# A change to a kernel

A Trainium2 kernel in raw Bass. Each change is traced through the code before it is run; then its result is given, and at the end why.

## The inputs

From the reference program:

~~~python
D_MODEL = 1024
BATCH = 1
SEQ = 2048
DEPTH = 1
GRID_W = 64
HEAD_DIM = 64
N_Q_HEADS = 8
N_KV_HEADS = 2
Q_PER_KV = N_Q_HEADS // N_KV_HEADS
ATTN_WIDTH = N_Q_HEADS * HEAD_DIM
KV_WIDTH = N_KV_HEADS * HEAD_DIM
N_FOURIER_GROUPS = 4
FOURIER_GROUP_DIM = 128
FOURIER_WIDTH = N_FOURIER_GROUPS * FOURIER_GROUP_DIM
IN_WIDTH = ATTN_WIDTH + 2 * KV_WIDTH + FOURIER_WIDTH + 2 * D_MODEL
ROPE_THETA = 10000.0
ROPE_PAIRS_PER_AXIS = HEAD_DIM // 4
Q_BLOCK = 128
D_FF = 2816
CONV_WIDTH = 3
NORM_EPS = 1e-6
kernel_name = "hybrid_gqa_fnet_convffn_block"
_drawn_inputs = setup_inputs
def setup_inputs(seed: int = 0) -> dict:
    key = jax.random.key(seed)
    ks = jax.random.split(key, 19)
    L = DEPTH
    def nrm(k, shape, scale):
        return jax.random.normal(k, shape, jnp.float32) * scale
    return {
        "x": nrm(ks[0], (BATCH, SEQ, D_MODEL), 1.0),
        "c": nrm(ks[1], (BATCH, D_MODEL), 1.0),
        "w_ada": nrm(ks[2], (L, D_MODEL, 6 * D_MODEL), 0.5 * D_MODEL ** -0.5),
        "b_ada": nrm(ks[3], (L, 6 * D_MODEL), 0.01),
        "mix_pre_g": 1.0 + nrm(ks[4], (L, D_MODEL), 0.02),
        "w_in": nrm(ks[5], (L, D_MODEL, IN_WIDTH), D_MODEL ** -0.5),
        "q_norm_g": 1.0 + nrm(ks[6], (L, HEAD_DIM), 0.02),
        "k_norm_g": 1.0 + nrm(ks[7], (L, HEAD_DIM), 0.02),
        "b_gate": nrm(ks[8], (L, 2 * D_MODEL), 0.01),
        "w_attn_branch": nrm(ks[9], (L, ATTN_WIDTH, D_MODEL), ATTN_WIDTH ** -0.5),
        "w_fourier_branch": nrm(ks[10], (L, FOURIER_WIDTH, D_MODEL), FOURIER_WIDTH ** -0.5),
        "w_out": nrm(ks[11], (L, D_MODEL, D_MODEL), D_MODEL ** -0.5),
        "mix_post_g": 1.0 + nrm(ks[12], (L, D_MODEL), 0.02),
        "ffn_pre_g": 1.0 + nrm(ks[13], (L, D_MODEL), 0.02),
        "w_up": nrm(ks[14], (L, D_MODEL, 2 * D_FF), D_MODEL ** -0.5),
        "conv_w": nrm(ks[15], (L, CONV_WIDTH, 2 * D_FF), CONV_WIDTH ** -0.5),
        "conv_b": nrm(ks[16], (L, 2 * D_FF), 0.01),
        "w_down": nrm(ks[17], (L, D_FF, D_MODEL), D_FF ** -0.5),
        "ffn_post_g": 1.0 + nrm(ks[18], (L, D_MODEL), 0.02),
    }
def setup_inputs(seed=0):
    import zlib
    import numpy as np
    out = dict(_drawn_inputs(seed))
    spreads = {}
    factors = {'b_ada': 3.787,
     'mix_pre_g': 8.0,
     'q_norm_g': 8.0,
     'k_norm_g': 8.0,
     'b_gate': 38.752,
     'mix_post_g': 8.0,
     'ffn_pre_g': 19.392,
     'conv_b': 40.302,
     'ffn_post_g': 33.136}
    for name, (base, spread) in spreads.items():
        noise = np.random.default_rng([zlib.crc32(name.encode()), seed]).standard_normal(out[name].shape)
        drawn = base * np.exp(spread * noise) if base else spread * noise
        out[name] = __import__('jax').numpy.asarray(drawn.astype(out[name].dtype))
    for name, factor in factors.items():
        out[name] = (out[name] * factor).astype(out[name].dtype)
    return out
~~~

## The kernel

This version passes the check below. Parts that the changes do not touch are left out, as marked.

~~~python
import math
from contextlib import ExitStack
import numpy as np
import concourse.bass as bass
from concourse import mybir
F32 = mybir.dt.float32
F32R = mybir.dt.float32r
ALU = mybir.AluOpType
ACT = mybir.ActivationFunctionType
AX = mybir.AxisListType
P = 128
D = 1024
S = 2048
KD = D // P
NT = S // P
BLK = 512
NB = S // BLK
HD = 64
NH = 8
NQC = NH * HD // P
NKV = 2
NG = 4
# ... lines 23 to 25 left out
HALF = S // 2
# ... lines 27 to 31 left out
class Res:
    def __init__(self, nc, tag):
        self.nc, self.tag, self.ctx, self.sem_nums = nc, tag, ExitStack(), []
# ... lines 35 to 38 left out
    def sb(self, name, shape, dt=F32):
        return self.ctx.enter_context(self.nc.sbuf_tensor(f"{self.tag}_{name}", shape, dt))
    def row_sb(self, name, shape, dt=F32):
# ... lines 42 to 46 left out
    def ps(self, name, shape, dt=F32):
        return self.ctx.enter_context(self.nc.psum_tensor(f"{self.tag}_{name}", shape, dt))
    def sem(self, name):
        handle = self.ctx.enter_context(self.nc.semaphore(f"{self.tag}_{name}"))
        self.sem_nums.append(handle.num)
        return handle
# ... lines 53 to 56 left out
def product3(pe, out, w_hi, w_lo, x_hi, x_lo, first, last):
    pe.matmul(out, w_hi, x_hi, start=first, stop=False)
    pe.matmul(out, w_hi, x_lo, start=False, stop=False)
    return pe.matmul(out, w_lo, x_hi, start=False, stop=last)
class Ada:
# ... lines 62 to 65 left out
    def __init__(self, r, c_act, w_ada, b_cols, b_ada, pre_g, post_g, ones, mod, gate_rows, first_w, slots, acc, rows,
                 ps_col, ps_row):
        self.c_act, self.w_ada, self.b_cols, self.b_ada = c_act, w_ada, b_cols, b_ada
        self.pre_g, self.post_g, self.ones, self.mod, self.gate_rows = pre_g, post_g, ones, mod, gate_rows
        self.first_w, self.slots, self.acc, self.rows = first_w, slots, acc, rows
        self.ps_col, self.ps_row = ps_col, ps_row
        self.bias = r.sb("ada_bias", [P, 6 * KD])
        self.gains = r.sb("ada_gains", [P, 2, KD])
        self.col = r.sb("ada_col", [P, KD])
        self.s_small, self.s_out = r.sem("ada_small"), r.sem("ada_stored")
        self.s_row = [r.sem(f"ada_rows_loaded{g}") for g in range(2)]
        self.s_pair = [r.sem(f"ada_first{i}") for i in range(KD)]
        self.s_w = [r.sem(f"ada_w{i}") for i in range(2)]
        self.s_acc, self.s_sum, self.s_fin = r.sem("ada_summed"), r.sem("ada_over_partitions"), r.sem("ada_steps")
# ... lines 80 to 82 left out
    def load_first(self, sp, i, first, last):
        at = self.PARTS[i] * D
        for k in range(first, last, 2):
            n = KD * i + k
            src = self.w_ada[k:k + 2, :, at:at + D].rearrange("k p d -> p k d")
# ... lines 88 to 90 left out
        at = self.PARTS[self.FIRST + i] * D
# ... lines 92 to 128 left out
    def finish(self, dve, i):
# ... lines 130 to 144 left out
        dst = self.mod[:, 2 * j + 1, :] if kind == "shift" else self.col[:]
# ... lines 146 to 153 left out
def first_phase(nc, x_d, ident_d, ident, ones, c_d, c_act, w_f, w_z, w_st0, h_hi, h_lo, h_at, f_d, ada_args):
    TB = BLK // P
    RING = 4
# ... lines 157 to 161 left out
    with Res(nc, "first") as r:
# ... lines 163 to 175 left out
        early = raw_lo[:].rearrange("p k (a d) -> p (k a) d", d=D)
# ... lines 177 to 180 left out
        rows = [(x[:, 1 + 2 * g, :], x[:, 2 + 2 * g, :]) for g in range(2)]
        ada = Ada(r, c_act, *ada_args, first_w, lambda u: w_ada[:, u, :], accs, rows, ps_col,
                  lambda g, n: ps[:, 2 * g + n, :])
        w_st = [w_st0[:].rearrange("p k m -> p (k m)"), w_ada[:, 0, :], w_ada[:, 1, :], out[:].rearrange("p a f -> p (a f)")]
        s_x = [r.sem(f"x{i}") for i in range(XS)]
        s_x1 = [r.sem(f"x_second{i}") for i in range(TB)]
        s_w = [r.sem(f"w{i}") for i in range(KD // 2)]
# ... lines 188 to 205 left out
        with r.block() as block:
# ... lines 207 to 247 left out
            def _(act):
# ... lines 249 to 258 left out
                def unit(b, k):
                    cols = slice(b * BLK, (b + 1) * BLK)
                    act.wait_ge(s_tr, KD * b + k + 1)
                    scale, shift = ada.mod[:, 0, k:k + 1], ada.mod[:, 1, k:k + 1]
                    src = ps[:, k % RING, :]
# ... lines 264 to 302 left out
            def _(dve):
# ... lines 304 to 316 left out
                def low(b, k):
                    cols = slice(b * BLK, (b + 1) * BLK)
                    dve.wait_ge(s_hi, KD * b + k + 1)
                    if b == 0 and k in ON_DVE:
                        dve.wait_ge(s_fd, ON_DVE.index(k) + 1)
                    dve.tensor_tensor(h_lo[:, k, cols], raw_lo[:, k, cols], h_hi[:, k, cols], ALU.subtract).then_inc(s_lo, 1)
# ... lines 323 to 366 left out
            def _(pe):
# ... lines 368 to 377 left out
                def products(t, k):
                    cols = slice(t * P, (t + 1) * P)
                    if k == 0 and t >= FB:
                        pe.wait_ge(s_ev, t - FB + 1)
                    pe.wait_ge(s_lo, t // TB * KD + k + 1)
                    m = product3(pe, ps_f[:, t % FB, :], h_hi[:, k, cols], h_lo[:, k, cols], w_hi[:, k, :], w_lo[:, k, :],
                                 k == 0, k == KD - 1)
                    if k == KD - 1:
                        m.then_inc(s_mm, 1)
# ... lines 387 to 420 left out
def proj_phase(nc, w_z, w_st0, hT_hi, hT_lo, b_gate, qk_g, rope_cos, rope_sin, head_mean_d, ident, f_d, qk_d, gates_d,
# ... lines 422 to 430 left out
    with Res(nc, "proj") as r:
        w_st = [w_st0, r.sb("w_st1", [P, KD, P])]
# ... lines 433 to 451 left out
        ps_a, ps_b = (r.ps(f"ps{i}", [P, 2, BLK]) for i in range(2))
# ... lines 453 to 457 left out
        s_w = [r.sem(f"w_loaded{i}") for i in range(2)]
# ... lines 459 to 468 left out
        s_st = [r.pool_dma_sem(f"rotated_stored{n}") for n in range(NB)]
# ... lines 470 to 476 left out
        with r.block() as block:
# ... lines 478 to 686 left out
            def _(dve):
# ... lines 688 to 719 left out
                def split_v(n):
                    src = ps_sw[:, n % 2, :].rearrange("p (t a d) -> p a t d", a=NKV, d=HD)
# ... lines 722 to 753 left out
            def _(pe):
# ... lines 755 to 789 left out
                def max_scores(m):
# ... lines 791 to 803 left out
                    for a in range(2):
                        rows = slice(a * HD, (a + 1) * HD)
# ... lines 806 to 819 left out
def fourier_phase(nc, heads, z_d, t_pos, t_chan, yT_d, used_sems):
    with Res(nc, "fft") as r:
# ... lines 822 to 836 left out
        PIECES = [(0, 3, False), (3, 3, False), (6, 3, False), (1, 4, True), (5, 3, True)]
        NY = len(PIECES)
# ... lines 839 to 844 left out
        with r.block() as block:
# ... lines 846 to 870 left out
            def _(act):
# ... lines 872 to 879 left out
                def copy_y(g, j):
                    kk, m, mirrored = PIECES[j]
# ... lines 882 to 885 left out
                    src = ps_y[:, (NY * g + j) % 4, 0:m * P].rearrange("p (k m) -> p k m", k=m)
                    dst = at[:, kk:kk + m, :]
                    if mirrored:
                        dst = at[:, N1 - kk - m + 1:N1 - kk + 1, :][:, ::-1, ::-1]
# ... lines 890 to 906 left out
            def _(dve):
                def split_table(n, hi, lo, src):
                    dve.tensor_copy(hi, src).then_inc(s_tabs, 1)
                    dve.wait_ge(s_tabs, 2 * n + 1)
                    dve.tensor_tensor(lo, src, hi, ALU.subtract).then_inc(s_tabs, 1)
                def low_part(g, b):
# ... lines 913 to 915 left out
                    dve.tensor_tensor(g_lo[:, g % 2, :, 2 * b:2 * b + m, :].rearrange("p c k m -> p k c m"),
                                      ps_g[:, c % 2, 0:m * 2 * P].rearrange("p (k c m) -> p k c m", k=m, c=2),
                                      g_hi[:, g % 2, :, 2 * b:2 * b + m, :].rearrange("p c k m -> p k c m"),
                                      ALU.subtract).then_inc(s_glo, 1)
# ... lines 920 to 931 left out
            def _(pe):
# ... lines 933 to 949 left out
                def y_products(g, j):
                    kk, m, mirrored = PIECES[j]
# ... lines 952 to 958 left out
                    sine = slice(2 * P, 3 * P) if mirrored else slice(P, 2 * P)
                    at = ps_y[:, n % 4, 0:m * P]
                    product3(pe, at, tc_hi[:, 0:P], tc_lo[:, 0:P], g_hi[:, g % 2, 0, kk:kk + m, :],
                             g_lo[:, g % 2, 0, kk:kk + m, :], True, False)
                    product3(pe, at, tc_hi[:, sine], tc_lo[:, sine], g_hi[:, g % 2, 1, kk:kk + m, :],
# ... lines 964 to 969 stand in the diff
        self.kv = [r.sb(f"kv{a}", [P, 3, S], F32R) for a in range(NKV)]
        self.q1, self.q2 = ([r.sb(f"{n}_0", [P, S], F32R)] for n in ("q1", "q2"))
        self.s_kv = [r.sem(f"kv_loaded{a}") for a in range(NKV)]
        self.s_q = [r.sem(f"q_loaded{i}") for i in range(2)]
        self.s_zero = r.sem("constant_rows")
    def load_kv(self, sp, a):
        rows = slice(a * HD, (a + 1) * HD)
        kv = self.kv[a][:].bitcast(F32)
        for dst, src in ((kv[0:HD, 0, :], self.qk_d[0, NQC, rows, :]), (kv[HD:P, 0, :], self.qk_d[1, NQC, rows, :]),
                         (kv[:, 1, :], self.v_d[a]), (kv[0:HD, 2, :], self.qk_d[0, NQC, rows, :])):
            sp.dma_start(dst, src).then_inc(self.s_kv[a], 16)
    def load_q(self, sp, h):
        u, c, rows = h % 2, h // 2, slice(h % 2 * HD, (h % 2 + 1) * HD)
        q1, q2 = (q[u][:].bitcast(F32) for q in (self.q1, self.q2))
        for dst, src in ((q1[0:HD, :], self.qk_d[0, c, rows, :]), (q1[HD:P, :], self.qk_d[0, c, rows, :]),
                         (q2[0:HD, :], self.qk_d[1, c, rows, :]), (q2[HD:HD + 1, :], self.m_d[h:h + 1, :])):
            sp.dma_start(dst, src).then_inc(self.s_q[u], 16)
    def second_slot(self, r):
        for n, slots in (("q1", self.q1), ("q2", self.q2)):
            slots.append(r.sb(f"{n}_1", [P, S], F32R))
    def zeros_of_q(self, engine, u):
        engine.memset(self.q2[u][HD:P, :].bitcast(F32), 0.0).then_inc(self.s_zero, 1)
    def rows_of_k(self, engine):
        for a in range(NKV):
            engine.memset(self.kv[a][HD:P, 2, :].bitcast(F32), 0.0).then_inc(self.s_zero, 1)
# ... lines 995 to 1001 stand in the diff
    NBLK = NH * NB
    LAG = 4
    LO_LAG = 2
    RING = 8
    SCALE = HD ** -0.5
    with Res(nc, "att") as r:
        heads.second_slot(r)
        kv, q1, q2 = heads.kv, heads.q1, heads.q2
# ... lines 1010 to 1019 left out
        ps_r = r.ps("ps_r", [P, BLK])
        s_s, s_exp, s_hi, s_lo, s_pv = (r.sem(n) for n in ("scores", "exp", "p_hi", "p_lo", "pv"))
        s_add, s_fold, s_ones = r.sem("added"), r.sem("fold_steps"), r.sem("ones_rounded")
# ... lines 1023 to 1028 stand in the diff
        with r.block() as block:
            @block.sync
            def _(sp):
                def store(b):
                    h, qb = divmod(b, NB)
                    cols = slice(qb * BLK, (qb + 1) * BLK)
                    sp.wait_ge(s_oc, b + 1)
                    for half in range(2):
# ... lines 1037 to 1042 stand in the diff
                        if h:
                            sp.wait_ge(s_s, NB * KP * h)
                        else:
# ... lines 1046 to 1054 stand in the diff
                    act.wait_ge(s_s, s + 1)
                    if s >= RING:
                        act.wait_ge(s_lo, s - RING + 1)
                        act.wait_ge(s_add, added(s - RING))
                    act.activation(prob[:, s % RING, :], ps_s[:, s % 3, :], ACT.Exp, scale=SCALE).then_inc(s_exp, 1)
                def hi(s):
                    act.wait_ge(s_exp, s + 1)
                    if s >= LAG:
                        act.wait_ge(s_pv, s - LAG + 1)
                    act.activation(prob_hi[:, s % LAG, :], prob[:, s % RING, :], ACT.Copy).then_inc(s_hi, 1)
                def copies(b):
                    act.wait_ge(s_sum, b + 1)
                    if b >= 2:
                        act.wait_ge(s_rst[b % 2], 16 * (b // 2))
                    act.activation(row[:, b % 2, :], ps_r[0:1, :], ACT.Copy).then_inc(s_rc, 1)
                    act.wait_ge(s_pv, KP * (b + 1))
                    if b >= 2:
                        act.wait_ge(s_st[b % 2], 32 * (b // 2))
                    act.activation(o_sb[:, b % 2, :], ps_o[:], ACT.Copy).then_inc(s_oc, 1)
                def sum_hi(b):
# ... lines 1075 to 1077 left out
                    act.activation(acc_hi[:, b % 2, :], acc[:, b % 2, 0:BLK], ACT.Copy).then_inc(s_fold, 1)
# ... lines 1079 to 1090 left out
            def _(dve):
# ... lines 1092 to 1110 left out
                heads.zeros_of_q(dve, 1)
                dve.tensor_copy(ones_r[:], ones[:]).then_inc(s_ones, 1)
                def sum_lo(b):
                    dve.wait_ge(s_fold, 3 * b + 2)
                    dve.tensor_tensor(acc_lo[:, b % 2, :], acc[:, b % 2, 0:BLK], acc_hi[:, b % 2, :], ALU.subtract)\
                        .then_inc(s_fold, 1)
                for s in range(NS):
                    lo(s)
# ... lines 1119 to 1124 stand in the diff
                def scores(s):
                    b, kp = divmod(s, KP)
                    h, qb = divmod(b, NB)
                    cols = slice(qb * BLK, (qb + 1) * BLK)
                    if s == 0:
                        pe.wait_ge(heads.s_zero, heads.FIRST_ROWS)
                    if s < 2 * NB * KP and b % NB == 0 and kp == 0:
                        pe.wait_ge(heads.s_kv[h], 64)
                    if qb == 0 and kp == 0:
                        pe.wait_ge(heads.s_q[h % 2], 64 * (h // 2 + 1))
# ... lines 1135 to 1142 left out
                def pv(s):
# ... lines 1144 to 1155 left out
                    m.then_inc(s_pv, 1)
# ... lines 1157 to 1180 left out
class Place:
    def __init__(self, nc, tag, at):
        self.nc, self.tag, self.at = nc, tag, at
    def sb(self, name, shape, dt=F32):
        made = self.nc.alloc_sbuf_tensor_at(f"{self.tag}_{name}", shape, dt, offset=self.at)
        size = math.prod(shape[1:]) * (2 if dt == mybir.dt.bfloat16 else 4)
        self.at += (size + 31) // 32 * 32
        assert self.at <= self.nc.sbuf_usable_end, (name, self.at)
        return made
    def row_sb(self, name, shape, dt=F32):
        first = self.at
        made = self.sb(name, shape, dt)
        self.at = first + (self.at - first + ROW - 1) // ROW * ROW
# ... lines 1194 to 1202 stand in the diff
        self.high_at = self.h_at + 2 * KD * HALF * 4
        self.y_at = self.high_at + 2 * KD * BLK * 4
        self.after_y = self.y_at + self.SLOTS * D * 4
        self.y = Place(nc, "second", self.y_at).sb("y", [P, self.SLOTS, D])
        place = Place(nc, "second", self.after_y)
        self.stats = place.sb("stats", [P, 4 * BLK // P])
        self.after_stats = place.at
        place = Place(nc, "second", self.h_at)
        self.h_lo, self.h_hi = (place.sb(n, [P, KD, HALF], F32R) for n in ("h_lo", "h_hi"))
        self.ps_a = r.ps("ps_a", [P, 2, 2, BLK])
        self.ps_b = r.ps("ps_b", [P, 4, BLK])
        self.s_y, self.s_x1 = r.sem("y"), r.sem("x1")
        self.s_x1st = [r.pool_dma_sem(f"x1_stored{j}") for j in range(BLK // P)]
        self.s_h = [r.sem(f"h_loaded{k}") for k in range(KD)]
        self.wu = UpWeights(r, Place(nc, "up", self.w_st_at), w_up)
        self.s_hst = [r.sem(f"h_stored{i}") for i in range(2)]
        self.s_hst_last = [r.sem(f"last_h_stored{i}") for i in range(4)]
        names = ("squares2", "mean2", "root2", "rstd2", "scaled2", "turned2", "full2", "hi2", "lo2")
        (self.s_sq, self.s_mean, self.s_std, self.s_rstd, self.s_xn, self.s_tr, self.s_full, self.s_hi,
         self.s_lo) = (r.sem(n) for n in names)
    def load_h(self, sp, half, k):
        for part, h in enumerate((self.h_hi, self.h_lo)):
            sp.dma_start(h[:, k, :].bitcast(F32), self.h_d[part, k, :, half * HALF:(half + 1) * HALF])\
                .then_inc(self.s_h[k], 16)
class Norm2:
    TB = BLK // P
    def __init__(self, sec, x1, stats, staged, stored, first, junk, banks):
        self.sec, self.x1, self.staged, self.junk, self.banks = sec, x1, staged, junk, banks
        self.stored, self.first, self.slots = stored, KD * first, len(stored)
        self.sums, self.mean, self.std, self.rstd = (stats[:, i * self.TB:(i + 1) * self.TB] for i in range(4))
    def squares(self, act, b, j):
# ... lines 1234 to 1236 left out
        act.activation(self.junk, self.x1[:, j, :], ACT.Square, accum_out=self.sums[:, j:j + 1]).then_inc(s.s_sq, 1)
# ... lines 1238 to 1240 left out
    def rstd_of_rows(self, dve, b):
        s = self.sec
        dve.wait_ge(s.s_sq, self.TB * (b + 1))
        dve.tensor_scalar(self.mean, self.sums, 1.0 / D, EPS, ALU.mult, ALU.add).then_inc(s.s_mean, 1)
        dve.wait_ge(s.s_std, b + 1)
        dve.reciprocal(self.rstd, self.std).then_inc(s.s_rstd, 1)
    def scale_rows_dve(self, dve, b, first, last):
        s = self.sec
        dve.wait_ge(s.s_rstd, b + 1)
        for j in range(first, last):
            dve.wait_ge(s.s_x1st[j], 16 * (b + 1))
            dve.tensor_scalar(self.x1[:, j, :], self.x1[:, j, :], self.rstd[:, j:j + 1], None, ALU.mult).then_inc(s.s_xn, 1)
    def scale_rows_act(self, act, b, first, last):
        s = self.sec
        act.wait_ge(s.s_rstd, b + 1)
        for j in range(first, last):
            act.wait_ge(s.s_x1st[j], 16 * (b + 1))
            act.activation(self.x1[:, j, :], self.x1[:, j, :], ACT.Copy, scale=self.rstd[:, j:j + 1]).then_inc(s.s_xn, 1)
# ... lines 1259 to 1276 left out
        for dst, done in ((full, s.s_full), (hi.bitcast(F32R), s.s_hi)):
            act.activation(dst, self.banks[:, k % 4, :], ACT.Identity, bias=s.shift[:, k:k + 1], scale=s.scale[:, k:k + 1])\
                .then_inc(done, 1)
    def low(self, dve, b, k):
        s = self.sec
        _, _, full, hi = self.slot(b, k)
        dve.wait_ge(s.s_hi, KD * b + k + 1)
        dve.tensor_tensor(full.bitcast(F32R), full, hi.bitcast(F32R), ALU.subtract).then_inc(s.s_lo, 1)
    def store(self, act, b, k):
        s = self.sec
        u, _, full, hi = self.slot(b, k)
        cols = slice(b * BLK, (b + 1) * BLK)
        act.wait_ge(s.s_lo, KD * b + k + 1)
        for part, src in enumerate((hi, full)):
            act.dma_start(s.h_d[part, k, :, cols], src).then_inc(self.stored[u], 16)
def mixing(nc, r, sec, x_d, w_branch, w_out_d, o_d, sums_d, rec_d, yT_d, gates_d, gate_rows, x1_d):
    TB = BLK // P
    KB = NQC
# ... lines 1295 to 1300 stand in the diff
    assert low.at == sec.h_at
    wb_hi, wb_lo = (low.sb(n, [P, 2, KD, P], F32R) for n in ("wb_hi", "wb_lo"))
    st_a, st_b = (low.sb(n, [P, KB, BLK]) for n in ("st_a", "st_b"))
    act_hi, act_lo = (low.sb(n, [P, KD, BLK], F32R) for n in ("act_hi", "act_lo"))
    assert low.at == sec.high_at
    mg_hi, mg_lo = (low.sb(n, [P, KD, BLK], F32R) for n in ("mg_hi", "mg_lo"))
    gate = low.sb("gate", [P, 2, 2, BLK])
# ... lines 1308 to 1314 stand in the diff
    stats = low.sb("stats", [P, 8])
    sums, mean, std, rstd = (stats[:, 2 * i:2 * i + 2] for i in range(4))
    x_staged = x[:].rearrange("p a (c q) -> p (a c) q", q=BLK)
    x1_staged = x1[:, 0:2, :].rearrange("p a (c q) -> p (a c) q", q=BLK)
    ps_b, ps_y = sec.ps_a, sec.ps_b[:].rearrange("p (a c) q -> p a (c q)", a=2)
    norm2 = Norm2(sec, x1, sec.stats[:], x_staged, sec.s_hst, 0, junk[:], sec.ps_b)
    s_w = [r.sem(f"w_loaded{i}") for i in range(2)]
    s_wo = [r.sem(f"w_out_loaded{i}") for i in range(2)]
    s_wohi, s_wolo = r.sem("w_out_hi_made"), r.sem("w_out_lo_made")
# ... lines 1324 to 1330 stand in the diff
    s_sq, s_mean, s_std, s_rstd, s_n1 = (r.sem(n) for n in ("squares", "mean", "root", "rstd", "scaled"))
    def sync(sp):
        def load_w(i):
            if i >= 2:
                sp.wait_ge(s_wlo, i - 1)
            sp.dma_start(w_st[:, i % 2, :], w_branch[i % KD]).then_inc(s_w[i % 2], 16)
        def load_w_out(k):
# ... lines 1338 to 1347 stand in the diff
        def load_rec(b, dst):
            for t in range(2):
                src = rec_d.rearrange("(c t) s -> t c s", t=2)[t:t + 1, :, b * BLK:(b + 1) * BLK]
                sp.dma_start(dst[t * HD:(t + 1) * HD, :, :], src.broadcast_to([HD, KB, BLK])).then_inc(s_rb, 16)
        def load_y(b):
            sp.dma_start(st_b[:], yT_d.rearrange("g c s -> c g s")[:, :, b * BLK:(b + 1) * BLK]).then_inc(s_yt, 16)
# ... lines 1354 to 1371 stand in the diff
                    load_w(KD * (b + 1) + u)
            for j in range(TB):
                n = TB * b + j
# ... lines 1375 to 1377 left out
                    for u in range(2):
                        sp.wait_ge(sec.s_hst[u], 32 * KD // 2 * b)
                if n >= 2:
# ... lines 1381 to 1390 stand in the diff
                    for u in range(2):
                        wu.load(sp, 0, u)
                    sp.wait_ge(s_br, KD * NB)
                    load_h(0, 4)
                if j == 2 and last:
# ... lines 1396 to 1412 stand in the diff
        for n in range(NT):
            pool.wait_ge(s_x1, n + 1)
            pool.dma_start(x1_d[n], x1[:, n % TB, :]).then_inc(s_st[n % TB], 16)
    def scalar(act):
# ... lines 1417 to 1423 stand in the diff
            act.wait_ge(s_mg, 5 * (KD * b + m) + 3)
            if b and m == 0:
                act.wait_ge(s_y, TB * b)
# ... lines 1427 to 1433 stand in the diff
                    act.activation(wo_hi[:, m, :], x[:, m % 2, :], ACT.Copy).then_inc(s_wohi, 1)
                    merged_hi(b, m)
                    continue
# ... lines 1437 to 1451 left out
            for j in range(TB):
# ... lines 1453 to 1459 left out
                act.activation(junk[:], ps_y[:, j % 2, :], ACT.Square, accum_out=sums[:, j % 2:j % 2 + 1])\
                    .then_inc(s_sq, 1)
                act.wait_ge(s_mean, n + 1)
                act.activation(std[:, j % 2:j % 2 + 1], mean[:, j % 2:j % 2 + 1], ACT.Sqrt).then_inc(s_std, 1)
                if j:
# ... lines 1465 to 1470 stand in the diff
        def branch_lo(i):
# ... lines 1472 to 1496 stand in the diff
                dve.wait_ge(s_act, n + 3)
# ... lines 1498 to 1509 stand in the diff
            i = KD * b + m
            n = 5 * i
            dve.wait_ge(s_gate[m % 2], 32 * (i // 2 + 1))
# ... lines 1513 to 1515 left out
            ga, gf = gate[:, m % 2, 0, :], gate[:, m % 2, 1, :]
            dve.tensor_tensor(ga, ps_b[:, m % 2, 0, :], ga, ALU.mult).then_inc(s_mg, 1)
            dve.tensor_tensor(gf, ps_b[:, m % 2, 1, :], gf, ALU.mult).then_inc(s_mg, 1)
            dve.wait_ge(s_mg, n + 2)
            dve.tensor_tensor(ga, ga, gf, ALU.add).then_inc(s_mg, 1)
        def merged_lo(b, m):
            dve.wait_ge(s_mg, 5 * (KD * b + m) + 4)
            dve.tensor_tensor(mg_lo[:, m, :], gate[:, m % 2, 0, :], mg_hi[:, m, :], ALU.subtract).then_inc(s_mg, 1)
# ... lines 1524 to 1533 stand in the diff
                    continue
                if m == 0:
                    norm2.rstd_of_rows(dve, b - 1)
                    norm2.scale_rows_dve(dve, b - 1, 0, 2)
                for k in TURNS.get(m, ()):
                    norm2.low(dve, b - 1, k)
                merged_lo(b, m)
            for j in range(TB):
# ... lines 1542 to 1550 left out
                dve.tensor_scalar(mean[:, u:u + 1], sums[:, u:u + 1], 1.0 / D, EPS, ALU.mult, ALU.add)\
                    .then_inc(s_mean, 1)
                dve.wait_ge(s_std, n + 1)
                dve.reciprocal(rstd[:, u:u + 1], std[:, u:u + 1]).then_inc(s_rstd, 1)
                dve.wait_ge(s_rstd, n + 1)
                if j == 0 and b:
                    dve.wait_ge(sec.s_tr, KD * b)
                dve.scalar_tensor_tensor(x1[:, j, :], ps_y[:, u, :], rstd[:, u:u + 1], g1[:], ALU.mult, ALU.mult)\
                    .then_inc(s_n1, 1)
# ... lines 1560 to 1586 stand in the diff
                        norm2.turn(pe, b - 1, k)
            for j in range(TB):
                n = TB * b + j
                rows = slice(j * P, (j + 1) * P)
# ... lines 1591 to 1594 left out
                for k in range(KD):
                    if j == 0:
                        pe.wait_ge(s_mg, 5 * (KD * b + k + 1))
# ... lines 1598 to 1605 left out
class UpWeights:
    def __init__(self, r, place, w_up):
        self.w_up = w_up
        self.st = place.sb("w_st", [P, 2, D])
        self.w_hi, self.w_lo = (place.sb(n, [P, 2, KD, P], F32R) for n in ("wu_hi", "wu_lo"))
        self.after = place.at
        self.s_w = [r.sem(f"wu_loaded{i}") for i in range(2)]
        self.s_whi, self.s_wlo = r.sem("wu_hi_made"), r.sem("wu_lo_made")
    def load(self, sp, i, j):
        if i:
            sp.wait_ge(self.s_wlo, 2 * i + j - 1)
        sp.dma_start(self.st[:, j, :], self.w_up[2 * (i % NP) + j]).then_inc(self.s_w[j], 16)
    def high_part(self, act, i, j):
        act.wait_ge(self.s_w[j], 16 * i + 16)
        act.activation(self.w_hi[:, j, :, :].rearrange("p k m -> p (k m)"), self.st[:, j, :], ACT.Copy)\
            .then_inc(self.s_whi, 1)
    def low_part(self, dve, i, j):
        dve.wait_ge(self.s_whi, 2 * i + j + 1)
        dve.tensor_tensor(self.w_lo[:, j, :, :].rearrange("p k m -> p (k m)"), self.st[:, j, :],
                          self.w_hi[:, j, :, :].rearrange("p k m -> p (k m)"), ALU.subtract).then_inc(self.s_wlo, 1)
def feeding(nc, r, sec, w_dn, conv, gate_rows, gk_d, x1_d, out_d):
# ... lines 1627 to 1642 left out
    low = Place(nc, "ffn", wu.after)
# ... lines 1644 to 1650 left out
    sums, std, rstd = (low.sb(n, [P, NT]) for n in ("sums", "std", "rstd"))
# ... lines 1652 to 1665 left out
    s_st = r.sem("second_half_stored")
    s_cw, s_wd, s_init, s_g2 = (r.sem(n) for n in ("conv_loaded", "wd_loaded", "init", "g2_loaded"))
    s_whi, s_wlo, s_dhi, s_dlo = wu.s_whi, wu.s_wlo, r.sem("wd_hi_made"), r.sem("wd_lo_made")
    s_up, s_u, s_cs, s_cd, s_ge, s_g, s_ghi, s_glo = (
        r.sem(n) for n in ("up", "u_copied", "conv_steps", "conv", "gelu", "g", "g_hi_made", "g_lo_made"))
    s_gst, s_gk = ([r.sem(f"{n}{v}") for v in range(2)] for n in ("g_stored", "g_loaded"))
    s_dn, s_y, s_sq, s_std, s_rstd, s_n, s_o, s_last = (
        r.sem(n) for n in ("down", "y_added", "squares", "root", "rstd", "scaled", "out", "last_out"))
# ... lines 1674 to 1743 left out
    def scalar(act):
# ... lines 1745 to 1753 left out
        def take_down(i):
            half = half_of(i)
# ... lines 1756 to 2014 left out
def program(nc, x, c, w_ada, b_cols, b_ada, pre_g, post_g, w_f, w_z, b_gate, qk_g, w_branch, w_out, w_up, conv, w_dn,
            t_pos, t_chan, rope_cos, rope_sin, head_mean, ident_d, out, scratch_kind="Internal"):
    def scratch(name, shape, dt=F32):
        return nc.dram_tensor(f"scratch_{name}", shape, dt, kind=scratch_kind).ap()
    gate_rows = scratch("gate_rows", [P, 2, D])
    f_d = scratch("f", [NT, P, FW])
    qk_d = scratch("qk", [2, NQC + 1, P, S])
    gates_d = scratch("gates", [NB, 2 * KD, P, BLK])
    yT_d = scratch("yT", [NG, P, S])
# ... lines 2024 to 2026 left out
    o_d = scratch("o", [2, NH, HD, S])
    sums_d = scratch("sums", [NH, S])
    rec_d = scratch("rec", [NH, S])
    x1_d = scratch("x1", [NT, P, D])
    h_d = scratch("h", [2, KD, P, S])
    gk_d = scratch("gk", [NP, 2, P, P - 1])
    with Res(nc, "keep") as keep:
        ident = keep.sb("ident", [P, P])
        ones = keep.sb("ones", [P, P])
        mod = keep.sb("mod", [P, 4, KD])
        c_act = keep.sb("c_act", [P, KD])
        with Res(nc, "h1") as h1:
            h_at = (nc.sbuf_base + 31) // 32 * 32
            h_hi, h_lo = (h1.sb(n, [P, KD, S], F32R) for n in ("hi", "lo"))
            w_st0 = h1.sb("w_st0", [P, KD, P])
            first_sem = first_phase(nc, x, ident_d, ident, ones, c, c_act, w_f, w_z, w_st0, h_hi, h_lo, h_at, f_d,
                                    (w_ada, b_cols, b_ada, pre_g, post_g, ones, mod, gate_rows))
# ... lines 2044 to 2054 stand in the diff
                second_phase(second, mix, feed)
def tables():
    n2, k2 = np.arange(P)[:, None], np.arange(P)[None, :]
    pos = np.empty((K1, P, 3, P))
    for k1 in range(K1):
        a = 2 * np.pi * ((n2 * (k1 + N1 * k2)) % S) / S
        pos[k1, :, 0], pos[k1, :, 1], pos[k1, :, 2] = np.sin(a), np.cos(a), -np.sin(a)
    a = 2 * np.pi * ((n2 * k2) % P) / P
    chan = np.stack([np.cos(a), np.sin(a), -np.sin(a)], 1) / math.sqrt(S * P)
# ... lines 2064 to 2124 left out
~~~

## The check

Each version is built for the chip and then run in the instruction-level simulator with its race detector on. The run must end, and the outputs must be finite and agree with the reference within bounds. A version can fail by a data race, a semaphore race, a deadlock, NaN or inf, wrong values, a read of memory that it has not written, or a refusal by the build. The simulator fills memory that was never written with NaN and refuses most reads of bytes that still belong to an earlier tile.

## Change 1, to the kernel above

~~~diff
--- before.py
+++ after.py
@@ -964,6 +964,18 @@
                              g_lo[:, g % 2, 1, kk:kk + m, :], False, True).then_inc(s_y, 1)
                 for kind, g, i in steps:
                     (g_products if kind == "G" else y_products)(g, i)
+class Early:
+    SUMS = BLK // (P // NH)
+    def __init__(self, nc, at, q_at, x_at):
+        def sb(name, shape, offset):
+            return nc.alloc_sbuf_tensor_at(f"early_{name}", shape, F32, offset=offset)
+        self.w_st = sb("w_st", [P, 2, D], at)
+        self.o, self.y = sb("o", [P, NQC, BLK], q_at), sb("y", [P, NQC, BLK], q_at + S * 4)
+        self.at, self.x_at = at, x_at
+        self.g1 = sb("g1", [P, D], x_at - D * 4)
+        self.rec = sb("rec", [P, NQC, BLK], x_at)
+        self.o_second = sb("o_second", [P, NQC, BLK], x_at + 2 * D * 4)
+        self.sums = sb("sums", [P, self.SUMS], x_at + 4 * D * 4)
 class Heads:
     def __init__(self, r, qk_d, v_d, m_d):
         self.qk_d, self.v_d, self.m_d = qk_d, v_d, m_d
@@ -995,7 +1007,7 @@
             engine.wait_ge(self.s_zero, 2 * a + 1)
             engine.memset(self.kv[a][HD:HD + 1, 2, :].bitcast(F32), 1.0).then_inc(self.s_zero, 1)
     FIRST_ROWS, ALL_ROWS = 2 * NKV + 1, 2 * NKV + 2
-def attention_phase(nc, heads, ones, o_d, sums_d):
+def attention_phase(nc, heads, early, ones, o_d, sums_d, rec_d, yT_d, w_branch, gate_rows):
     KP = NT // 2
     KA = KP - 2
     NS = NH * NB * KP
@@ -1023,6 +1035,9 @@
         s_sum, s_rc, s_oc = (r.sem(n) for n in ("sum", "sum_copied", "o_copied"))
         s_st = [r.sem(f"o_stored{i}") for i in range(2)]
         s_rst = [r.sem(f"sum_stored{i}") for i in range(2)]
+        s_early, s_esum, s_erec, s_erst = (r.sem(n) for n in ("early_loaded", "early_sums", "early_rec", "early_rec_stored"))
+        s_eo, s_efull = r.sem("early_o_loaded"), r.sem("early_o_added")
+        assert nc.sbuf_base <= early.x_at - D * 4
         def added(s):
             b, kp = divmod(s, KP)
             return (KA - 1) * b + min(max(kp, 1), KA - 1)
@@ -1037,6 +1052,23 @@
                         sp.dma_start(o_d[half, h, :, cols], o_sb[half * HD:(half + 1) * HD, b % 2, :]).then_inc(s_st[b % 2], 16)
                     sp.wait_ge(s_rc, b + 1)
                     sp.dma_start(sums_d[h:h + 1, cols], row[:, b % 2, :]).then_inc(s_rst[b % 2], 16)
+                LAST = NBLK - NB
+                def load_early(b):
+                    sp.wait_ge(s_pv, KP * LAST)
+                    sp.wait_ge(s_rst[b % 2], 16 * (b // 2 + 1))
+                    for k in range(NH):
+                        rows = slice(k * P // NH, (k + 1) * P // NH)
+                        sp.dma_start(early.sums[rows, :], sums_d[k, 0:BLK].rearrange("(a q) -> a q", q=early.SUMS))\
+                            .then_inc(s_esum, 16)
+                    sp.wait_ge(s_st[b % 2], 32 * (b // 2 + 1))
+                    for half, dst in enumerate((early.o, early.o_second)):
+                        for t in range(2):
+                            src = o_d[half].rearrange("(c t) d s -> t d c s", t=2)[t][:, :, 0:BLK]
+                            sp.dma_start(dst[t * HD:(t + 1) * HD, :, :], src).then_inc(s_eo, 16)
+                    for u in range(2):
+                        sp.dma_start(early.w_st[:, u, :], w_branch[u]).then_inc(s_early, 16)
+                    sp.dma_start(early.y[:], yT_d.rearrange("g c s -> c g s")[:, :, 0:BLK]).then_inc(s_early, 16)
+                    sp.dma_start(early.g1[:], gate_rows).then_inc(s_early, 16)
                 for b in range(NBLK):
                     h, qb = divmod(b, NB)
                     if qb == 1 and h + 1 < NH:
@@ -1046,9 +1078,25 @@
                             sp.wait_ge(heads.s_zero, heads.ALL_ROWS)
                         heads.load_q(sp, h + 1)
                     store(b)
+                    if b == LAST:
+                        load_early(b)
+                    if b == LAST + 1:
+                        sp.wait_ge(s_erec, 1)
+                        for k in range(NH):
+                            rows = slice(k * P // NH, (k + 1) * P // NH)
+                            sp.dma_start(rec_d[k, 0:BLK].rearrange("(a q) -> a q", q=early.SUMS), early.sums[rows, :])\
+                                .then_inc(s_erst, 16)
+                    if b == LAST + 2:
+                        sp.wait_ge(s_erst, 16 * NH)
+                        for t in range(2):
+                            src = rec_d.rearrange("(c t) s -> t c s", t=2)[t:t + 1, :, 0:BLK]
+                            sp.dma_start(early.rec[t * HD:(t + 1) * HD, :, :], src.broadcast_to([HD, NQC, BLK]))\
+                                .then_inc(s_early, 16)
                 for i in range(2):
                     sp.wait_ge(s_st[i], 16 * NBLK)
                     sp.wait_ge(s_rst[i], 8 * NBLK)
+                sp.wait_ge(s_eo, 64)
+                sp.wait_ge(s_early, 16 * 6)
             @block.scalar
             def _(act):
                 def exp(s):
@@ -1119,6 +1167,9 @@
                     add(s)
                     if s % KP == 0 and s:
                         sum_lo(s // KP - 1)
+                    if s == KP * (NBLK - 2) + 2:
+                        dve.wait_ge(s_esum, 16 * NH)
+                        dve.reciprocal(early.sums[:], early.sums[:]).then_inc(s_erec, 1)
                 sum_lo(NBLK - 1)
             @block.tensor
             def _(pe):
@@ -1194,9 +1245,11 @@
         return made
 class Second:
     SLOTS = NT // 2 + 1
-    def __init__(self, nc, r, w_up, h_d, ident, scale, shift):
+    def __init__(self, nc, r, early, w_up, h_d, ident, scale, shift):
+        self.early = early
         self.h_d, self.ident, self.scale, self.shift = h_d, ident, scale, shift
         base = (nc.sbuf_base + 31) // 32 * 32
+        assert base == early.at
         self.w_st_at = base
         self.low_at = base + 2 * D * 4
         self.h_at = self.low_at + 2 * KD * D * 4
@@ -1295,6 +1348,7 @@
     AS = 6
     TURNS = {1: [0], 2: [1], 3: [2], 4: [3], 5: [4], 6: [5], 7: [6, 7]}
     wu = sec.wu
+    early = sec.early
     low = Place(nc, "merge", sec.w_st_at)
     w_st = low.sb("w_st", [P, 2, D])
     wo_hi, wo_lo = (low.sb(n, [P, KD, D], F32R) for n in ("wo_hi", "wo_lo"))
@@ -1308,7 +1362,7 @@
     g1 = low.sb("g1", [P, D])
     x = low.sb("x", [P, 2, D])
     x1 = sec.y[:, sec.SLOTS - TB:sec.SLOTS, :]
-    assert low.at == sec.after_y - TB * D * 4
+    assert low.at == sec.after_y - TB * D * 4 == early.x_at + 2 * D * 4
     low = Place(nc, "merge", sec.after_stats)
     junk = low.sb("junk", [P, D], mybir.dt.bfloat16)
     total = Place(nc, "merge", sec.after_stats).sb("total", [P, NH * S // P])
@@ -1324,7 +1378,9 @@
     s_gate = [r.sem(f"gates_loaded{i}") for i in range(2)]
     s_x = [r.sem(f"x_loaded{i}") for i in range(2)]
     s_st, s_y, s_x1 = sec.s_x1st, sec.s_y, sec.s_x1
-    s_o, s_yt, s_g1 = r.sem("o_loaded"), r.sem("yT_loaded"), r.sem("g1_loaded")
+    s_o, s_yt = r.sem("o_loaded"), r.sem("yT_loaded")
+    s_yhi, s_ylo, s_oadd, s_om, s_ohi, s_olo = (
+        r.sem(f"first_{n}") for n in ("y_hi", "y_lo", "o_added", "o_times_rec", "o_hi", "o_lo"))
     s_sums, s_rec, s_recst, s_rb = (r.sem(n) for n in ("sums_loaded", "rec_made", "rec_stored", "rec_loaded"))
     s_whi, s_wlo, s_act, s_br, s_mg = (
         r.sem(n) for n in ("w_hi_made", "w_lo_made", "act_steps", "branch", "merge_steps"))
@@ -1338,10 +1394,10 @@
             if k >= 2:
                 sp.wait_ge(s_wolo, k - 1)
             sp.dma_start(x[:, k % 2, :], w_out_d[k]).then_inc(s_wo[k % 2], 16)
-        def load_o(b, second=st_b):
-            if b:
-                sp.wait_ge(s_act, AS * b)
-            for half, dst in ((0, st_a), (1, second)):
+        def load_o(b):
+            if b >= 2:
+                sp.wait_ge(s_act, AS * (b - 1))
+            for half, dst in ((0, st_a), (1, st_b)):
                 for t in range(2):
                     src = o_d[half].rearrange("(c t) d s -> t d c s", t=2)[t][:, :, b * BLK:(b + 1) * BLK]
                     sp.dma_start(dst[t * HD:(t + 1) * HD, :, :], src).then_inc(s_o, 16)
@@ -1354,18 +1410,25 @@
         def load_h(first, last):
             for k in range(first, last):
                 sec.load_h(sp, 0, k)
+        def load_gates(b, m):
+            for j in range(2):
+                sp.dma_start(gate[:, m % 2, j, :], gates_d[b, 2 * m + j]).then_inc(s_gate[m % 2], 16)
         def body(b):
             last = b == NB - 1
             for m in range(KD):
                 i = KD * b + m
-                if m >= 2:
+                if b == 0 and m + 2 < KD:
+                    load_w(m + 2)
+                if b and m >= 2:
                     load_w(i)
                 if i >= 2:
                     sp.wait_ge(s_mg, 5 * (i - 1))
-                for j in range(2):
-                    sp.dma_start(gate[:, m % 2, j, :], gates_d[b, 2 * m + j]).then_inc(s_gate[m % 2], 16)
+                    load_gates(b, m)
                 if b == 0:
                     load_w_out(m)
+            if b == 0:
+                sp.wait_ge(s_rec, 1)
+                sp.dma_start(rec_d.rearrange("h (a b) -> (h a) b", b=P), total[:]).then_inc(s_recst, 16)
             if not last:
                 load_o(b + 1)
                 for u in range(2):
@@ -1381,10 +1444,12 @@
                     sp.wait_ge(s_x1, n - 1)
                 sp.dma_start(x[:, j % 2, :], x_d[n]).then_inc(s_x[j % 2], 16)
                 if j == 0 and not last:
-                    sp.wait_ge(s_act, AS * (b + 1) + 1)
+                    sp.wait_ge(s_act, AS * b + 1)
+                    if b == 0:
+                        sp.wait_ge(s_recst, 16)
                     load_rec(b + 1, st_b)
                 if j == 1 and not last:
-                    sp.wait_ge(s_act, AS * (b + 1) + 2)
+                    sp.wait_ge(s_act, AS * b + 2)
                     load_y(b + 1)
                 if j == 1 and last:
                     sp.wait_ge(s_wlo, KD * NB)
@@ -1396,17 +1461,10 @@
                     load_h(4, 6)
                 if j == 3 and last:
                     load_h(6, KD)
+        for m in range(2):
+            load_gates(0, m)
         sp.dma_start(total[:], sums_d.rearrange("h (a b) -> (h a) b", b=P)).then_inc(s_sums, 16)
-        load_w(0)
-        load_y(0)
-        sp.wait_ge(s_rec, 1)
-        sp.dma_start(rec_d.rearrange("h (a b) -> (h a) b", b=P), total[:]).then_inc(s_recst, 16)
-        load_o(0, x1_staged)
-        sp.wait_ge(s_recst, 16)
-        load_rec(0, x_staged)
-        load_w(1)
-        sp.dma_start(g1[:], gate_rows).then_inc(s_g1, 16)
-        sp.wait_ge(s_act, AS - 2)
+        sp.wait_ge(s_om, KB)
         for b in range(NB):
             body(b)
     def gpsimd(pool):
@@ -1417,7 +1475,7 @@
         def branch_hi(i):
             if i >= 2:
                 act.wait_ge(s_br, i - 1)
-            act.wait_ge(s_w[i % 2], 16 * (i // 2) + 16)
+                act.wait_ge(s_w[i % 2], 16 * (i // 2))
             act.activation(wb_hi[:, i % 2, :, :].rearrange("p k m -> p (k m)"), w_st[:, i % 2, :], ACT.Copy)\
                 .then_inc(s_whi, 1)
         def merged_hi(b, m):
@@ -1427,7 +1485,9 @@
             act.activation(mg_hi[:, m, :], gate[:, m % 2, 0, :], ACT.Copy).then_inc(s_mg, 1)
         def body(b):
             for m in range(KD):
-                if m < KD - 1 and (m or not b):
+                if b == 0 and m + 2 < KD:
+                    branch_hi(m + 2)
+                if b and 0 < m < KD - 1:
                     branch_hi(KD * b + m + 1)
                 if b == 0:
                     act.wait_ge(s_wo[m % 2], 16 * (m // 2 + 1))
@@ -1465,6 +1525,12 @@
                     act.wait_ge(s_x1, n)
                     norm2.squares(act, b, j - 1)
         branch_hi(0)
+        for k in range(KB):
+            act.activation(act_hi[:, KB + k, :], early.y[:, k, :], ACT.Copy).then_inc(s_yhi, 1)
+        branch_hi(1)
+        for k in range(KB):
+            act.wait_ge(s_om, k + 1)
+            act.activation(act_hi[:, k, :], early.o[:, k, :], ACT.Copy).then_inc(s_ohi, 1)
         for b in range(NB):
             body(b)
     def vector(dve):
@@ -1472,25 +1538,27 @@
             dve.wait_ge(s_whi, i + 1)
             dve.tensor_tensor(wb_lo[:, i % 2, :, :].rearrange("p k m -> p (k m)"), w_st[:, i % 2, :],
                               wb_hi[:, i % 2, :, :].rearrange("p k m -> p (k m)"), ALU.subtract).then_inc(s_wlo, 1)
-        def split_first_acts():
-            dve.wait_ge(s_yt, 16)
-            dve.tensor_copy(act_hi[:, KB:KD, :], st_b[:]).then_inc(s_act, 1)
-            dve.wait_ge(s_act, 1)
-            dve.tensor_tensor(act_lo[:, KB:KD, :], st_b[:], act_hi[:, KB:KD, :], ALU.subtract).then_inc(s_act, 1)
-            dve.wait_ge(s_o, 64)
-            dve.tensor_tensor(st_a[:], st_a[:], x1_staged, ALU.add).then_inc(s_act, 1)
-            dve.wait_ge(s_act, 3)
-            dve.wait_ge(s_rb, 32)
-            dve.tensor_tensor(st_a[:], st_a[:], x_staged, ALU.mult).then_inc(s_act, 1)
-            dve.wait_ge(s_act, 4)
-            dve.tensor_copy(act_hi[:, 0:KB, :], st_a[:]).then_inc(s_act, 1)
-            dve.wait_ge(s_act, 5)
-            dve.tensor_tensor(act_lo[:, 0:KB, :], st_a[:], act_hi[:, 0:KB, :], ALU.subtract).then_inc(s_act, 1)
+        def first_y_lo():
+            for k in range(KB):
+                dve.wait_ge(s_yhi, k + 1)
+                dve.tensor_tensor(act_lo[:, KB + k, :], early.y[:, k, :], act_hi[:, KB + k, :], ALU.subtract).then_inc(s_ylo, 1)
+        def first_o():
+            def low(k):
+                dve.wait_ge(s_ohi, k + 1)
+                dve.tensor_tensor(act_lo[:, k, :], early.o[:, k, :], act_hi[:, k, :], ALU.subtract).then_inc(s_olo, 1)
+            for k in range(KB):
+                at = early.o[:, k, :]
+                dve.tensor_tensor(at, at, early.o_second[:, k, :], ALU.add).then_inc(s_oadd, 1)
+                dve.wait_ge(s_oadd, k + 1)
+                dve.tensor_tensor(at, at, early.rec[:, k, :], ALU.mult).then_inc(s_om, 1)
+                if k:
+                    low(k - 1)
+            low(KB - 1)
         def split_acts(b, part):
-            n = AS * b
+            n = AS * (b - 1)
             if part == 1:
                 dve.wait_ge(s_act, n + 1)
-                dve.wait_ge(s_rb, 32 * (b + 1))
+                dve.wait_ge(s_rb, 32 * b)
                 dve.tensor_tensor(st_a[:], st_a[:], st_b[:], ALU.mult).then_inc(s_act, 1)
                 dve.wait_ge(s_act, n + 2)
                 dve.tensor_copy(act_hi[:, 0:KB, :], st_a[:]).then_inc(s_act, 1)
@@ -1498,12 +1566,12 @@
                 dve.tensor_tensor(act_lo[:, 0:KB, :], st_a[:], act_hi[:, 0:KB, :], ALU.subtract).then_inc(s_act, 1)
                 return
             if part == 2:
-                dve.wait_ge(s_yt, 16 * (b + 1))
+                dve.wait_ge(s_yt, 16 * b)
                 dve.tensor_copy(act_hi[:, KB:KD, :], st_b[:]).then_inc(s_act, 1)
                 dve.wait_ge(s_act, n + 5)
                 dve.tensor_tensor(act_lo[:, KB:KD, :], st_b[:], act_hi[:, KB:KD, :], ALU.subtract).then_inc(s_act, 1)
                 return
-            dve.wait_ge(s_o, 64 * (b + 1))
+            dve.wait_ge(s_o, 64 * b)
             dve.wait_ge(s_br, KD * b)
             dve.tensor_tensor(st_a[:], st_a[:], st_b[:], ALU.add).then_inc(s_act, 1)
         def merge(b, m):
@@ -1524,10 +1592,12 @@
         def body(b):
             last = b == NB - 1
             for m in range(KD):
-                if m < KD - 1 and (m or not b):
+                if b and 0 < m < KD - 1:
                     branch_lo(KD * b + m + 1)
                 merge(b, m)
                 if b == 0:
+                    if m + 2 < KD:
+                        branch_lo(m + 2)
                     dve.wait_ge(s_wohi, m + 1)
                     dve.tensor_tensor(wo_lo[:, m, :], x[:, m % 2, :], wo_hi[:, m, :], ALU.subtract).then_inc(s_wolo, 1)
                     merged_lo(b, m)
@@ -1560,27 +1630,37 @@
                 dve.wait_ge(s_n1, n + 1)
                 dve.wait_ge(s_x[u], 16 * (n // 2 + 1))
                 dve.tensor_tensor(x1[:, j, :], x1[:, j, :], x[:, u, :], ALU.add).then_inc(s_x1, 1)
+        branch_lo(0)
+        first_y_lo()
+        branch_lo(1)
+        first_o()
         dve.wait_ge(s_sums, 16)
         dve.reciprocal(total[:], total[:]).then_inc(s_rec, 1)
-        branch_lo(0)
-        split_first_acts()
-        dve.wait_ge(s_g1, 16)
         for b in range(NB):
             body(b)
     def tensor(pe):
+        def products(m, branch, b):
+            u = m % 2
+            for k in range(KB):
+                kk = branch * KB + k
+                if b == 0 and m == 0:
+                    pe.wait_ge(s_ylo if branch else s_olo, k + 1)
+                q = product3(pe, ps_b[:, u, branch, :], wb_hi[:, u, kk, :], wb_lo[:, u, kk, :],
+                             act_hi[:, kk, :], act_lo[:, kk, :], k == 0, k == KB - 1)
+            return q
+        for m in range(2):
+            pe.wait_ge(s_wlo, m + 1)
+            products(m, 1, 0)
         for b in range(NB):
-            pe.wait_ge(s_act, AS * (b + 1))
+            if b:
+                pe.wait_ge(s_act, AS * b)
             for m in range(KD):
                 i = KD * b + m
-                u = m % 2
                 pe.wait_ge(s_wlo, i + 1)
                 if i >= 2:
-                    pe.wait_ge(s_mg, 5 * (i - 1))
-                for branch in range(2):
-                    for k in range(KB):
-                        kk = branch * KB + k
-                        q = product3(pe, ps_b[:, u, branch, :], wb_hi[:, u, kk, :], wb_lo[:, u, kk, :],
-                                     act_hi[:, kk, :], act_lo[:, kk, :], k == 0, k == KB - 1)
+                    pe.wait_ge(s_mg, 5 * (i - 2) + 2)
+                    products(m, 1, b)
+                q = products(m, 0, b)
                 q.then_inc(s_br, 1)
                 if b:
                     for k in TURNS.get(m, ()):
@@ -2044,11 +2124,14 @@
             kept = proj_phase(nc, w_z, w_st0, h_hi, h_lo, b_gate, qk_g, rope_cos, rope_sin, head_mean, ident, f_d,
                               qk_d, gates_d, z_d, v_d, m_d)
         with Res(nc, "heads") as shared:
+            at = (nc.sbuf_base + 31) // 32 * 32
             heads = Heads(shared, qk_d, v_d, m_d)
+            q_at = (nc.sbuf_base + 31) // 32 * 32 - 2 * S * 4
+            early = Early(nc, at, q_at, at + 2 * D * 4 + 2 * KD * (D + HALF + BLK) * 4 + 2 * 2 * BLK * 4 + D * 4)
             fourier_phase(nc, heads, z_d, t_pos, t_chan, yT_d, range(first_sem, kept[0].num))
-            attention_phase(nc, heads, ones, o_d, sums_d)
+            attention_phase(nc, heads, early, ones, o_d, sums_d, rec_d, yT_d, w_branch, gate_rows[:, 0, :])
         with Res(nc, "second") as second:
-            sec = Second(nc, second, w_up, h_d, ident, mod[:, 2, :], mod[:, 3, :])
+            sec = Second(nc, second, early, w_up, h_d, ident, mod[:, 2, :], mod[:, 3, :])
             with Res(nc, "mix") as m, Res(nc, "feed") as f:
                 mix = mixing(nc, m, sec, x, w_branch, w_out, o_d, sums_d, rec_d, yT_d, gates_d, gate_rows[:, 0, :], x1_d)
                 feed = feeding(nc, f, sec, w_dn, conv, gate_rows[:, 1, :], gk_d, x1_d, out)
~~~

### Trace

1. Hunks in order.
- `Early`: F32 tensors at fixed addresses (w_st, o, y, g1, rec, o_second, sums).
- `attention_phase`: semaphores `s_early, s_esum, s_erec, s_erst, s_eo, s_efull`; an assert on `nc.sbuf_base`; `load_early`; sync steps at b = 28, 29, 30; closing waits; one DVE reciprocal.
- `Second`: takes `early` and asserts `base == early.at`.
- `mixing` setup: address assert, new `first_*` semaphores, `s_g1` gone.
- Sync: `load_o` indices, `load_gates`, moved `rec_d` store, shifted `s_act` counts, new prologue.
- ACT: `branch_hi` two ahead in block 0, per-k splits of the first activations.
- DVE: `first_y_lo`, `first_o`, `s_act`/`s_rb`/`s_yt`/`s_o` shifted by one block.
- PE: `products`, branch 1 first, PSUM wait `5*(i-2)+2`.
- `program`: computes `at`, `q_at`, `x_at`.

2. Addresses, relative to `at`. Each kv takes 3*2048*4 = 24576 B, so q1_0 starts at 49152 and q2_0 at 57344, ending at 65536. `q_at` is 65536-16384 = 49152, so early.o fills q1_0 and early.y fills q2_0. early.w_st is 0..8192, inside kv0. x_at = 8192+163840+8192+4096 = 184320. In `mixing`: y_at = 8192+65536+65536+32768 = 172032, gate ends at 180224, g1 ends at 184320, x ends at 192512. g1 and x therefore match Early, and o_second covers x1 slots 0 and 1. Both asserts hold. The attention assert depends partly on allocations in left-out lines.

3. Do early loads overwrite live attention data? LAST = 28, and `sp.wait_ge(s_pv, KP * LAST)` is 224, the last pv of head 6. Head 7 loads q slot 1. Whether kv is chosen by `h % 2` or `h // 4`, head 7 uses kv1. The PE completes matmuls in program order, per the Trainium skill's TensorE page, so the reads of kv0 and q slot 0 are over.

4. Are the DRAM sources complete? Columns 0:512 of head k come from b = 4k, all even. `s_rst[0]` >= 16*15 = 240 and `s_st[0]` >= 32*15 = 480 are exactly all increments issued through b = 28. The full count means landed data. The sums view is [16, 32] on each side. `s_esum` and `s_erst` reach 128, `s_eo` 64, and `s_early` has 2+1+1+2 = 6 DMAs = 96. All counts close.

5. Can attention deadlock? DVE waits `s_esum` at s = 8*30+2 = 242. That needs store(28), whose fold ended at s = 232 on DVE. ACT's own wait on `s_lo` allows up to exp(250). The sync wait on `s_erec` follows store(29), whose fold is at s = 240, and copies(31) needs only store(29). No cycle appears in the printed lines.

6. Second-phase start. `branch_hi(0)` reads merge w_st, whose bytes were written as early.w_st; g1 is the same case. Both were awaited through `s_early` >= 96 before the attention block ended, so the bytes are initialized. The address equality of step 2 makes them the right bytes.

7. Splits of block 0. ACT copies y into act_hi[4..7]. DVE waits `s_yhi` k+1 before subtracting. For o, add, `s_oadd`, multiply, `s_om`, ACT copy and `s_ohi` are chained. early.o/y lie in wo_lo (40960..73728), which DVE writes only after all these reads; ACT's reads are covered by `s_yhi` and `s_ohi`. Loads into x overwrite early.rec only after `sp.wait_ge(s_om, KB)`. Closed.

8. Weights. At b=0, m=0 sync loads w 2 after `s_wlo` >= 1; ACT waits `s_br` >= 1 and `s_w[0]` >= 16; DVE follows `s_whi` >= 3. At m=5 the same holds for w 7. At i=10, `s_w[0]` must reach 80: loads 2,4,6,8,10 give 5*16. Closed.

9. PSUM. At i=2 PE waits `s_mg` >= 2, so DVE has read both banks of slot 0. At i=9 it waits 37: merge 7 steps 1 and 2. The last, i=31, waits 147. merged_lo(m) precedes merge(m+1) on DVE, so the thresholds name these steps. Each branch has its own bank, so its start flag clears only its own group. Gates are reloaded at 5*(i-1), after all merge steps.

10. Shifted `s_act`: for b=1, n=0; load_rec waits 1, load_y waits 2, PE waits 6. For b=3, n=12 and PE waits 18. load_o(1) fills previously unused st_a/st_b; load_o(2) waits 6. These agree.

11. The moved store of `total`. After the m loop of block 0, sync does `sp.wait_ge(s_rec, 1)` and then issues the DMA reading `total[:]`, increment `s_recst`. `total` is placed at `sec.after_stats`: [P, 128] F32, 512 B. `junk` starts at the same `sec.after_stats`: [P, 1024] bf16, 2048 B. So junk covers every byte of total. Does anything make ACT's first write to junk wait for that DMA?

12. The first such write is `act.activation(junk[:], ps_y[:, j % 2, :], ACT.Square, ...)` at b=0, j=0. Its printed inputs come from PE, which needs `s_mg` to 40 and the w_out splits. Neither depends on `s_recst`. The only printed wait on it is sync's `sp.wait_ge(s_recst, 16)` at j=0, after the x load of n=0. From there the order runs to load_rec(1), `s_rb`, and DVE's block-1 split, which gates block 1 on PE rather than ACT's square of n=0.

13. Was there an order before? The removed prologue waited `s_recst` >= 16 before load_rec(0). DVE waited `s_rb` >= 32, PE waited `s_act` >= 6, and products, merges and ps_y followed. Every junk write was after the DMA. The removal of this chain takes that path away. Lines 1453 to 1459 are left out but unchanged, and the old chain made a wait on `s_recst` there unnecessary; no printed line supplies one.

14. Could queue order close it? The store is issued before load_o(1) and the x load of n=0, but the Trainium skill's DMA page says only the completion semaphore shows a DMA finished. The store might usually finish in time. If it ran late, squares would reach rec_d for blocks 1 to 3.

15. Weighing. Placement, counts, PSUM reuse and deadlock checks close on the printed lines. The exposed pair is the DMA read of `total` against ACT's write of `junk` at n=0, unordered on every schedule. The race detector is expected to report it, before any value comparison. The remaining doubt is a wait in the left-out ACT lines.

Verdict before the run: it fails with a data race (chance of passing: 14 in 100).

### Result

The version read memory that it had not written, or went out of bounds.

~~~text
RuntimeError: Attempt to read data for sbuf tensor merge_w_st_13549 (id: 83) accessed memory that's potentially conflicting with
  - early_w_st_6651 (line 971, 
~~~

## Trying a fix

The message, cut after "(line 971,", names a read through merge_w_st_13549 of bytes that belong to early_w_st_6651. `load_early` fills the weights by `early.w_st`; `mixing` allocates another `w_st` at the same address. The new prologue dropped `load_w(0)` and `load_w(1)`, so `branch_hi(0)` reads the second tensor before anything is written through it. Equal addresses, on which step 6 relied, are not enough. Removing the load of `g1` made the same slip: `scalar_tensor_tensor` reads merge `g1`, filled only as `early.g1`. A repair must read through the writing tensors and keep the layout; aliasing both names mends every use, where changing the first reads alone would need a case split. If steps 11 to 13 also hold, `junk` needs a wait on `s_recst` before its first write over `total`.

~~~diff
--- before.py
+++ after.py
@@ -1350,6 +1350,6 @@
     wu = sec.wu
     early = sec.early
-    low = Place(nc, "merge", sec.w_st_at)
-    w_st = low.sb("w_st", [P, 2, D])
+    low = Place(nc, "merge", sec.low_at)
+    w_st = early.w_st
     wo_hi, wo_lo = (low.sb(n, [P, KD, D], F32R) for n in ("wo_hi", "wo_lo"))
     assert low.at == sec.h_at
@@ -1360,5 +1360,6 @@
     mg_hi, mg_lo = (low.sb(n, [P, KD, BLK], F32R) for n in ("mg_hi", "mg_lo"))
     gate = low.sb("gate", [P, 2, 2, BLK])
-    g1 = low.sb("g1", [P, D])
+    g1 = early.g1
+    low.at += D * 4
     x = low.sb("x", [P, 2, D])
     x1 = sec.y[:, sec.SLOTS - TB:sec.SLOTS, :]
@@ -1518,4 +1519,6 @@
                     act.wait_ge(s_sq, n)
                     act.wait_ge(sec.s_sq, n - 1 if j else n)
+                if b == 0 and j == 0:
+                    act.wait_ge(s_recst, 16)
                 act.activation(junk[:], ps_y[:, j % 2, :], ACT.Square, accum_out=sums[:, j % 2:j % 2 + 1])\
                     .then_inc(s_sq, 1)
~~~

Both inherited buffers are now read by the tensors that wrote them. `sec.low_at` is 8192 bytes past the base and `low.at` still grows by 4096 for `g1`, so the address asserts hold. The new ACT wait needs one DMA that sync issues before its row loop, after DVE's reciprocal; neither needs a square, so no cycle appears. The doubt left is a hidden ordering fault in block 0 or in a left-out line. Chance of passing: 77 in 100.

The patched version passed the check.

The run confirms the patch. For the reported fault it only quiets the check: the same bytes are read, and every early load is kept (not run on a chip). The try's "`junk` needs a wait" is not proven. It guesses at left-out lines 1437 to 1459, and no run tested the `g1` hunk alone. If order already stands there, the wait is superfluous. No other printed place needs mending.

## Why change 1 failed

The deciding rule comes from the check's statement: the simulator refuses most reads of bytes that still belong to an earlier tile. Before the change, `load_w(0)`, `load_w(1)` and the `g1` load wrote through the tensors that `mixing` read, which protected these reads.

By the code both names cover the same bytes with the same shape and dtype, and `s_early` is waited to 96, so for this fault only the checker objects.

The trace in hindsight. Step 6 is the wrong one: "so the bytes are initialized. The address equality of step 2 makes them the right bytes." It had the correct pair in hand and did not ask which tensor owned the bytes. By contrast, `first_y_lo` and `first_o` read through `early.y`, `early.o` and `early.rec`, the names their loads wrote.

Steps 11 to 15 rested the forecast on `total` and `junk`. The 512 and 2048 byte figures are right, but no run reported that pair. Step 15 expected a data race to be reported first, and the run stopped on the ownership of `early.w_st` instead; its claim that the placement checks close also left that question out. The patched version adds a wait there, so its pass does not show whether the pair was exposed. "Unordered on every schedule" was too strong, as lines 1437 to 1459 are left out.

Step 14 also passes over a difference: the store only reads `total`. Within one ring a later packet's write comes after an earlier packet's read, so a wait on a later load could order the pair there. The address sums and semaphore counts of the other steps recount correctly.

To carry over. When two tensors share an SBUF address, as when a load moves into an earlier phase, check that each read goes through the tensor by which the bytes were last written. Matching addresses and a completed semaphore do not satisfy this simulator's ownership check.
